# A change to a kernel

A Trainium2 kernel in raw Bass. Each change is traced through the code before it is run; then its result is given, and at the end why.

## The inputs

From the reference program:

~~~python
D_MODEL = 1024
BATCH = 1
SEQ = 1024
DEPTH = 1
GRID_W = 64
CTX_LEN = 256
RWKV_WIDTH = 512
RWKV_HEAD = 64
RWKV_HEADS = RWKV_WIDTH // RWKV_HEAD
DECAY_LORA = 32
AAA_LORA = 32
GATE_LORA = 96
DIFF_WIDTH = D_MODEL - RWKV_WIDTH
DIFF_HEAD = 64
DIFF_HEADS = DIFF_WIDTH // (2 * DIFF_HEAD)
D_FF = 2816
CONV_W = 3
Q_BLOCK = 128
ROPE_THETA = 10000.0
NORM_EPS = 1e-6
LN_X_EPS = 64e-5
SUBLN_EPS = 1e-5
ATTN_SCALE = DIFF_HEAD ** -0.5
RWKV_SPLITS = (RWKV_WIDTH, 2 * RWKV_WIDTH, 3 * RWKV_WIDTH,
               3 * RWKV_WIDTH + DECAY_LORA, 3 * RWKV_WIDTH + DECAY_LORA + AAA_LORA)
RWKV_COLS = 3 * RWKV_WIDTH + DECAY_LORA + AAA_LORA + GATE_LORA
DIFF_QK = DIFF_HEADS * 2 * DIFF_HEAD
DIFF_V = DIFF_HEADS * 2 * DIFF_HEAD
IN_COLS = RWKV_COLS + 2 * DIFF_QK + DIFF_V
DEPTH_2 = 2
N_META = 16
N_MIXERS = 2
N_CONV_LAYERS = (DEPTH_2 + 1) // 2
N_GLA_LAYERS = DEPTH_2 // 2
DN_ALPHA = (2 * DEPTH_2) ** 0.25
DN_BETA = (8 * DEPTH_2) ** -0.25
LN_EPS = 1e-5
RMS_EPS = 1e-6
def setup_inputs(seed=0):
    out = dict(first_inputs(seed))
    for name, value in second_inputs(seed + 1).items():
        if name != "x":
            out[name + "_2"] = value
    return out
def setup_inputs(seed=0):
    import zlib
    import numpy as np
    out = dict(_drawn_inputs(seed))
    spreads = {}
    factors = {'g_pre_mix': 2.872,
     'g_post_mix': 3.077,
     'g_pre_ffn': 2.941,
     'g_post_ffn': 3.453,
     'w2_fwd': 7.788,
     'a0_fwd': 8.0,
     'w2_bwd': 8.0,
     'a0_bwd': 8.0,
     'ln_x_w': 5.985,
     'ln_x_b': 8.0,
     'lam_k1': 3.397,
     'lam_q2': 8.0,
     'subln_w': 4.074,
     'ffn_conv_b': 4.678,
     'conv_b_in_2': 8.0,
     'conv_b_dw_2': 8.0,
     'conv_norm_g_2': 8.0,
     'conv_norm_b_2': 8.0,
     'conv_b_out_2': 3.739,
     'gla_b_a_2': 8.0,
     'gla_norm_g_2': 8.0}
    for name, (base, spread) in spreads.items():
        noise = np.random.default_rng([zlib.crc32(name.encode()), seed]).standard_normal(out[name].shape)
        drawn = base * np.exp(spread * noise) if base else spread * noise
        out[name] = jnp.asarray(drawn.astype(out[name].dtype))
    for name, factor in factors.items():
        out[name] = (out[name] * factor).astype(out[name].dtype)
    return out
~~~

## The kernel

This version passes the check below. Parts that the changes do not touch are left out, as marked.

~~~python
from contextlib import ExitStack
from concourse import mybir
F32 = mybir.dt.float32
I32 = mybir.dt.int32
ALU = mybir.AluOpType
ACT = mybir.ActivationFunctionType
AX = mybir.AxisListType
P = 128
BANK = 512
D = 1024
KD = D // P
SEQ, CTX, META = 1024, 256, 16
RW, HEAD = 512, 64
LORA, GATE = 32, 96
# ... lines 15 to 18 left out
NT = SEQ // P
ALL = CTX + SEQ
# ... lines 21 to 25 left out
GK, GV = 128, 256
# ... lines 27 to 36 left out
    def then_inc(self, sem, by):
        return self
class Engine:
    def __init__(self, engine=None):
        self.e, self.covered = engine, {}
    def wait_ge(self, sem, value):
        if self.e is not None and self.covered.get(sem.name, 0) < value:
            self.covered[sem.name] = value
            self.e.wait_ge(sem, value)
# ... lines 46 to 51 left out
    def activation(self, out, in_, func, scale=1.0, bias=0.0, accum=None):
        if self.e is None:
            return Unissued()
        kw = {} if accum is None else {"accum_out": accum}
        return self.e.activation(out, in_, func, bias=bias, scale=scale, **kw)
# ... lines 57 to 60 left out
    def tt(self, out, a, b, op):
        return self.e.tensor_tensor(out, a, b, op) if self.e is not None else Unissued()
    def ts(self, out, a, s1, op0, s2=None, op1=None):
        if self.e is None:
            return Unissued()
        if op1 is None:
            return self.e.tensor_scalar(out, a, s1, None, op0)
        return self.e.tensor_scalar(out, a, s1, s2, op0, op1)
    def stt(self, out, a, s, b, op0, op1):
        return self.e.scalar_tensor_tensor(out, a, s, b, op0, op1) if self.e is not None else Unissued()
# ... lines 71 to 88 left out
    def select(self, out, in_, pattern, base, mult, op, fill=0.0):
# ... lines 90 to 93 left out
class Signal:
    def __init__(self, sem, by):
        self.sem, self.step, self.n, self.total, self.at = sem, by, 0, 0, {}
        self.numbered = False
    def tick(self, *key):
        self.n += self.step
        if key:
            self.note(*key)
        return self.sem, self.step
# ... lines 103 to 105 left out
    def by(self, *key):
        return self.sem, self.at[key] if self.numbered else self.at.get(key, 0)
    def now(self):
        return self.sem, self.n
    def final(self):
        return self.sem, self.total
# ... lines 112 to 118 left out
        self.turn, self.held, self.taken = -1, [None] * len(self.views), set()
    def take(self, *key):
        self.turn = (self.turn + 1) % len(self.views)
        before, self.held[self.turn] = self.held[self.turn], key
        assert key not in self.taken, key
# ... lines 124 to 126 left out
    def view(self, *key):
        return self.views[self.place.get(key, 0)]
    def end(self, key, *signals):
        self.ended[key] = signals
class Arena:
    def __init__(self, tensor, cols):
        self.t, self.at, self.cols = tensor, 0, cols
    def take(self, n, **shape):
        n0, self.at = self.at, self.at + n
        assert self.at <= self.cols, (self.at, self.cols)
        return self.view(n0, n, **shape)
    def view(self, at, n, **shape):
        v = self.t[:, at:at + n]
        if shape:
            names = list(shape)
            v = v.rearrange("p (" + " ".join(names) + " rest) -> p " + " ".join(names) + " rest", **shape)
        return v
class Stage:
    def __init__(self, k, name):
        self.t, self.v, self.s, self.g = (k.new_signal(f"{name}_{e}_done") for e in ("tensor", "vector", "scalar", "pool"))
    def ends(self):
        return [x.final() for x in (self.t, self.v, self.s, self.g)]
STAGES = ("opening", "heads", "softmax", "project", "scan", "scanout", "mix", "up", "down", "conformer", "gla")
class Kernel:
    def __init__(self, nc, io, ctx):
        self.nc, self.io, self.ctx = nc, io, ctx
        cols = 53200
        self.sb = Arena(ctx.enter_context(nc.sbuf_tensor("sbuf_all", [P, cols], F32)), cols)
# ... lines 155 to 158 left out
        self.bank = self.slots([self.ps[:, i * BANK:(i + 1) * BANK] for i in range(8)])
    def new_signal(self, name, by=1):
# ... lines 161 to 175 left out
def load_block(K, sy, key, w, c0, n, k0=0, k=KD):
# ... lines 177 to 182 left out
def open_block(K, eng, key, n, k=KD):
    eng.wait_ge(*K.dma(f"w{K.weights.place[key]}").by(*key))
    return block_view(K.weights.view(*key), n, k)
def open_bank(K, te, *key, ring=None):
    bank, ended = (ring or K.bank).take(*key)
    for s in ended:
        te.wait_ge(*s)
    return bank
# ... lines 191 to 194 left out
def parameter_groups(io):
# ... lines 196 to 200 left out
    for t in range(3):
        conv = io["rwkv_conv"]
# ... lines 203 to 215 left out
    sb, io = K.sb, K.io
    K.w_at = sb.at
    sb.take(3 * SLOT)
    K.weights = K.slots([sb.view(K.w_at + i * SLOT, SLOT) for i in range(3)])
    K.ident, K.ones = sb.take(P), sb.take(P)
    K.zero, K.spare = sb.view(42000, P), sb.view(42200, P * 7, m=7)
    K.staging = [sb.view(40000 + i * P, P) for i in range(7)]
    K.before_at = sb.at
    K.before, K.upto = sb.take(P), sb.take(P)
    K.later_at = sb.at
    K.later, K.from_ = sb.take(P), sb.take(P)
    K.level = {"upper": sb.take(P * 7, m=7), "lower": sb.take(P * 7, m=7)}
    K.heads = sb.take(P)
    K.groups = parameter_groups(io)
    total = sum(n for g in K.groups for _, _, n, _ in g)
    K.par = sb.take(total)
    K.col, K.par_at, K.group_at, at = {}, {}, [], 0
# ... lines 233 to 238 left out
    K.silu_c = sb.take(16).rearrange("p (k two) -> p k two", two=2)
    K.mod, K.modc = sb.take(48), sb.take(16)
    K.gs1, K.gs1c = sb.take(KD), sb.take(KD)
    K.hT_at = sb.at
    K.hT = sb.take(KD * ALL, k=KD)
    raw_at = 26200
    assert sb.at <= raw_at
    K.raw = sb.view(raw_at, 3 * 4 * D).rearrange("p (g i d) -> p g i d", g=3, i=4)
    K.raw_stat, K.raw_junk = sb.view(38500, 10), sb.view(38520, D)
    K.mod_row = [sb.view(43200 + i * 512, 512) for i in range(2)]
    K.silu_wide = sb.view(44300, KD * 32, k=KD)
    K.pick = sb.view(44560, 2)
    x = io["x"][0].rearrange("(i p) d -> p i d", p=P)
    cx = io["ctx"][0].rearrange("(i p) d -> p i d", p=P)
    K.row_groups = [(cx, 0, 2, 0), (x, 0, 4, CTX), (x, 4, 4, CTX + 512)]
# ... lines 254 to 260 left out
    for out, step, mult, op in ((K.before, 1, -1, ALU.is_gt), (K.upto, 1, -1, ALU.is_ge), (K.later, -1, 1, ALU.is_gt),
                                (K.from_, -1, 1, ALU.is_ge)):
# ... lines 263 to 278 left out
        for side, order in (("upper", K.before), ("lower", K.later)):
# ... lines 280 to 289 left out
    for _, ap, rows, width in K.groups[g]:
# ... lines 291 to 314 left out
    for g, (_, _, n, col) in enumerate(K.row_groups):
# ... lines 316 to 326 left out
def opening_vector(K, ve):
    O = K.opening
    V = O.v
# ... lines 330 to 359 left out
    def mod_turned(block):
        cols = slice(4 * block, 4 * block + 4)
# ... lines 362 to 367 left out
        _, _, n, col = K.row_groups[g]
# ... lines 369 to 403 left out
        bank = open_bank(K, te, "params", g)
# ... lines 405 to 407 left out
        bank = open_bank(K, te, "mod", block)
# ... lines 409 to 415 left out
        bank = open_bank(K, te, "mod_turned", block)
# ... lines 417 to 450 left out
    sb = K.sb
    K.yd_at = sb.at
    K.ydT = sb.take(4 * SEQ, h=4)
    K.q, K.k = sb.take(4 * SEQ, h=4), sb.take(4 * ALL, h=4)
    K.v = sb.take(10 * DIFF, i=10)
    at = sb.at
    K.cos, K.sin = sb.take(SEQ), sb.take(SEQ)
    K.rot = [sb.take(BANK), sb.take(BANK)]
    sb.at = at
    K.lam = sb.take(8)
    K.p0, K.p1 = [sb.take(ALL) for _ in range(3)], [sb.take(ALL) for _ in range(2)]
    K.pT = sb.take(ALL)
    K.stats = sb.take(4 * 16)
    K.ssq = sb.take(32)
    K.sq_junk = sb.take(P)
    K.o_rows = K.ydT.rearrange("p h (i e) -> p h i e", e=P)
    K.scores = [K.ps[:, 0:ALL], K.ps[:, ALL:2 * ALL]]
    K.turn_bank = {0: K.ps[:, 6 * BANK:7 * BANK], 4: K.ps[:, 7 * BANK:8 * BANK], 8: K.ps[:, 5 * BANK:5 * BANK + 256]}
    K.weigh_bank = K.ps[:, 5 * BANK + 256:5 * BANK + 384]
    K.score_done = K.new_signal("softmax_score_done")
    K.yd_dram = K.nc.dram_tensor("yd_spill", (P, 4, SEQ), F32).ap()
    sb.at = K.yd_at
# ... lines 473 to 500 left out
        bank = open_bank(K, te, "v", i)
# ... lines 502 to 538 left out
def heads_vector(K, ve):
# ... lines 540 to 542 left out
    def rope(n):
        ve.wait_ge(*K.dma("rope").final())
        for half in range(2):
            x, rot, cols = rope_views(K, n, half)
# ... lines 547 to 576 left out
        for part, (m, a, b) in SCORES.items():
# ... lines 578 to 584 left out
        for g, bank in K.turn_bank.items():
# ... lines 586 to 617 left out
    bank = open_bank(K, te, "yd", h, g)
# ... lines 619 to 627 left out
def softmax_vector(K, ve):
    A = K.softmax
    V = A.v
# ... lines 631 to 633 left out
    pair = lambda n: K.par[:, K.par_at[n]:K.par_at[n] + 2]
# ... lines 635 to 642 left out
        for part, written, col in TOPS:
# ... lines 644 to 680 left out
        h, step = (n - 12) // 8, (n - 12) % 8
# ... lines 682 to 699 left out
def softmax_scalar(K, se):
    A = K.softmax
    S = A.s
# ... lines 703 to 714 left out
        se.activation(to, K.scores[m], ACT.Exp, bias=s_[:, 6 + m:7 + m], accum=s_[:, 8 + m:9 + m]).then_inc(*S.tick("exp", n, m))
# ... lines 716 to 718 left out
        for g, bank in K.turn_bank.items():
# ... lines 720 to 728 left out
        se.activation(o, K.weigh_bank, ACT.Copy, scale=softmax_stats(K, n)[:, 10:11]).then_inc(*S.tick("weighed", n))
        se.wait_ge(*S.now())
        se.activation(K.sq_junk, o, ACT.Square, accum=K.ssq[:, h * NT + i:h * NT + i + 1]).then_inc(*S.tick("squared", n))
# ... lines 732 to 746 left out
    se.wait_ge(*A.v.final())
# ... lines 748 to 751 left out
LOWRANK = (("lconv", 0, 2 * LORA), ("gconv", 2 * LORA, GATE))
FIRST_SPAN = {"lconv": 0, "gconv": 1}
def project_memory(K):
    sb = K.sb
    K.vht = sb.take(20 * 256, i=20, j=4)
    K.wa, K.gl = sb.take(ALL), sb.take(SEQ)
    K.rkv = sb.take(8 * ALL, j=4, w=2)
    K.rk_pair = [K.rkv[:, 0], K.rkv[:, 1]]
# ... lines 760 to 765 stand in the diff
    K.reset = sb.view(K.before_at, 256)
    K.half_ident, K.minus_ident = sb.view(K.later_at, 64), sb.view(K.later_at + 64, 64)
    K.mod_acc = sb.view(at - 512, 512)
    K.rw_blocks = K.slots([K.weights.views[1], K.weights.views[0]])
    K.mod_blocks = K.slots(K.weights.views[2:3])
    K.rk_dram = K.nc.dram_tensor("rk_spill", (P, 2, 2, ALL), F32).ap()
def project_tensor(K, te):
    J, hT = K.project, K.hT
    def turn_values(j):
        te.wait_ge(*J.v.by("conv", 2, j))
        te.wait_ge(*J.g.by("constants"))
# ... lines 777 to 783 left out
    def mod_sum(block):
        te.wait_ge(*J.v.by("mod_products", block))
        bank = open_bank(K, te, "mod_sum", block)
# ... lines 787 to 793 left out
        bank = open_bank(K, te, name, s)
        product(te, bank[0:m, 0:b - a], lambda k: w[:, k, c0:c0 + m], lambda k: hT[:, k, a:b],
                KD).then_inc(*J.t.tick(name, s))
    K.bank.turn = -1
# ... lines 798 to 803 left out
    te.wait_ge(*K.softmax.s.final())
# ... lines 805 to 808 left out
    for n, (part, j) in enumerate(PROJECTED):
        if j == 0:
            w = open_project_block(K, te, ("rw", part), RW)
        for s, (a, b) in enumerate(RSPANS):
            bank = open_bank(K, te, "rw", part, j, s)
            product(te, bank[:, 0:b - a], lambda k: w[:, k, j * P:(j + 1) * P], lambda k: hT[:, k, a:b],
                    KD).then_inc(*J.t.tick("rw", part, j, s))
        if j == 3:
            K.rw_blocks.end(("rw", part), J.t.now())
        if 1 <= n <= 8:
# ... lines 819 to 824 stand in the diff
def project_scalar(K, se):
    J = K.project
    for s in (*K.softmax.ends(), K.dma("spill_yd").final()):
# ... lines 828 to 847 left out
    for n, (part, j) in enumerate(PROJECTED):
        raw_rows(P, "rw", part, j)
        if n == 1:
            se.wait_ge(*J.v.by("lowrank", "gconv"))
            wa, gl = K.wa[0:LORA, :], K.gl[0:GATE, :]
            se.activation(wa, wa, ACT.Tanh).then_inc(*J.s.tick())
# ... lines 854 to 859 stand in the diff
        ve.wait_ge(*s)
    def conv(dst, raw, taps, m, with_ctx, *key):
        pieces = ([(1, CTX, 0)] if with_ctx else []) + [(CTX + 2, SEQ, CTX if with_ctx else 0)]
        for at, n, to in pieces:
            out = dst[0:m, to:to + n]
            ve.wait_ge(*J.v.now())
            ve.ts(out, raw[0:m, at:at + n], taps[1], ALU.mult).then_inc(*J.v.tick())
            ve.wait_ge(*J.v.now())
            ve.stt(out, raw[0:m, at - 1:at - 1 + n], taps[0], out, ALU.mult, ALU.add).then_inc(*J.v.tick())
            ve.wait_ge(*J.v.now())
            ve.stt(out, raw[0:m, at + 1:at + 1 + n], taps[2], out, ALU.mult, ALU.add).then_inc(*J.v.tick(*key))
    def mod_products(block):
# ... lines 872 to 875 left out
        for k in range(KD):
            ck = K.silu_c[:, k, 0:1]
            ve.wait_ge(*J.v.now())
            if k == 0:
                ve.ts(K.mod_acc, w[:, k, :], ck, ALU.mult).then_inc(*J.v.tick())
            else:
                ve.stt(K.mod_acc, w[:, k, :], ck, K.mod_acc, ALU.mult, ALU.add).then_inc(*J.v.tick("mod_products", block))
        K.mod_blocks.end((block,), J.v.now())
    def mod_sum(block):
        cols = slice(4 * block, 4 * block + 4)
        ve.wait_ge(*J.t.by("mod_sum", block))
        ve.tt(K.mod[:, cols], K.bank.view("mod_sum", block)[:, 0:4], K.col["b_mod"][:, cols], ALU.add).then_inc(*J.v.tick())
# ... lines 888 to 893 left out
    for n, (part, j) in enumerate(PROJECTED):
# ... lines 895 to 897 left out
        ve.wait_ge(*J.s.by("raw", "rw", part, j))
        if part != 2 and j >= 2:
            ve.wait_ge(*J.t.by("values", 3, 16))
# ... lines 901 to 906 stand in the diff
    G = K.project.g
    for s in (*K.softmax.ends(), K.dma("spill_yd").final()):
        ge.wait_ge(*s)
    for raw in K.raws.views:
        for n in (0, CTX + 1, ALL + 2):
            ge.memset(raw[:, n:n + 1], 0.0).then_inc(*G.tick("pads"))
    for d, (strict, with_own) in enumerate(((K.before, K.upto), (K.later, K.from_))):
        for h, rows in enumerate(HALVES):
            for part, mask in enumerate((strict, with_own)):
                src = mask[rows, h * 64:(h + 1) * 64]
                ge.wait_ge(*G.now())
                ge.ts(K.chunk_mask[d][rows, part * 64:(part + 1) * 64], src, -1.0, ALU.mult).then_inc(*G.tick())
# ... lines 919 to 924 left out
    for h, rows in enumerate(HALVES):
# ... lines 926 to 929 left out
        ge.ts(K.minus_ident[rows, :], src, -1.0, ALU.mult).then_inc(*G.tick())
# ... lines 931 to 937 left out
def project_sync(K, sy):
# ... lines 939 to 961 left out
    sy.wait_ge(*K.project.t.by("rw", 0, 3, 2))
    lora = K.dma("lora")
    for d, n in enumerate(("fwd", "bwd")):
        sy.dma_start(K.lora[0:LORA, d, :], K.io[f"w2_{n}"][0]).then_inc(*lora.tick())
        sy.dma_start(K.lora[LORA:2 * LORA, d, :], K.io[f"a2_{n}"][0]).then_inc(*lora.tick())
    sy.dma_start(K.g2[0:GATE, :], K.io["g2"][0]).then_inc(*lora.tick())
    sy.wait_ge(*K.project.v.by("conv", 1, 3))
    sy.dma_start(K.rk_dram, K.rkv[:, 2:4]).then_inc(*K.dma("spill_rk").tick())
STREAMS = [(j, d) for j in range(4) for d in range(2)]
LANES = 4
NC, C = 20, 64
# ... lines 973 to 979 left out
PACE = 4200
HALF = ((0, 640), (640, 1280))
# ... lines 982 to 987 stand in the diff
    halves = lambda kind, s: [(kind, s, 0), (kind, s, 1)] if s >= 0 else []
    gone = lambda s: [("pass", 5 * s + 4, 3), ("state", 5 * s + 4, 2), ("kept", 5 * s + 4, 2)] if s >= 0 else []
    def step(engine, ns, name, *after):
        steps[name] = (engine, ns, after)
    for j in range(4):
        s = 2 * j - 1
        step("v", 1000, ("keys", j), *halves("removed", s), *halves("rates", s))
        step("s", 1270, ("key_squares", j), ("keys", j), *halves("key", s), *halves("bonus_terms", s))
# ... lines 996 to 1001 left out
    for s in streams:
# ... lines 1003 to 1008 left out
        for part in range(5):
# ... lines 1010 to 1014 left out
        for h in range(2):
# ... lines 1016 to 1025 left out
            step("v", 800, ("key", s, h), ("directed", s, h), ("exp_inverse", s, h), *gone(s - 2))
            step("v", 800, ("removed", s, h), ("exp_past", s, h), *(("key_scale", j, n) for n in range(3)))
            step("v", 700, ("bonus_terms", s, h), *halves("removed", s), *halves("directed", s))
        step("t", 1800, ("bonus", s), *halves("bonus_terms", s))
        step("v", 200, ("bonus_out", s), ("bonus", s))
    for gi in groups:
        s = GROUPS[gi][0]
        for pair in range(2):
# ... lines 1034 to 1040 stand in the diff
        step("v", 340, ("mirror", gi, 0), ("first", gi))
        for li in SCAN_LEVELS:
            last = li == SCAN_LEVELS[-1]
# ... lines 1044 to 1067 left out
def scan_orders():
    steps, hop = scan_steps(), {"t": 300, "v": 100, "s": 100}
    waiting, followers = {name: len(set(step[2])) for name, step in steps.items()}, {name: [] for name in steps}
    for name, (_, _, after) in steps.items():
        for x in set(after):
            followers[x].append(name)
    line = [name for name, n in waiting.items() if not n]
# ... lines 1075 to 1083 left out
        end = PACE * (4 * name[1] + name[2]) if name[0] == "pass" else PACE * 4 * len(GROUPS)
        due[name] = min([end, *(due[x] - hop[e] for x in followers[name])]) - ns
    ends, taken, turn_user = {}, [], {}
    free, orders, ready = {"t": 0, "v": 0, "s": 0}, {"t": [], "v": [], "s": []}, {"t": [], "v": [], "s": []}
    for name, n in waiting.items():
        if not n:
            ready[steps[name][0]].append((0, name))
    def earliest(at, name):
        if name[0] in EVACUATED:
            for out in taken[:len(taken) - 4 + SCAN_BANKS.get(name[0], 1)][-SCAN_BANKS.get(name[0], 1):] if len(taken) >= 4 else []:
                if out not in ends:
                    return None
                at = max(at, ends[out] + hop["v"])
        if name[0] in BUFFER_READ:
            user = turn_user.get((STREAMS[GROUPS[name[1]][0]][1], name[0], *name[2:]))
            if user is not None:
                if user not in ends:
# ... lines 1101 to 1106 stand in the diff
            choice = None
            for at, name in ready[e]:
                at = earliest(at, name)
# ... lines 1110 to 1117 left out
        ready[e] = [x for x in ready[e] if x[1] != name]
        end = ends[name] = free[e] = start + steps[name][1]
# ... lines 1120 to 1125 left out
        for x in followers[name]:
            waiting[x] -= 1
            if not waiting[x]:
# ... lines 1129 to 1131 left out
def scan_memory(K):
    sb = K.sb
    sb.at = K.w_at
    K.yacc = sb.take(16 * 256, i=16, j=4)
    K.kk = sb.take(ALL)
    K.lora = sb.take(2 * RW, d=2)
    K.g2 = sb.take(RW)
    K.state = [sb.take(C) for _ in range(2)]
    K.kept, K.used = sb.take(C), [sb.take(C) for _ in range(2)]
    K.bonus = sb.take(16 * 4, i=16)
    K.omka, K.rkh = sb.take(4), sb.take(4)
    K.key_norm = sb.take(20)
    K.gains = [sb.take(3 * NC) for _ in range(2)]
    K.turn_level = [[sb.take(4 * C, u=4) for _ in SCAN_LEVELS] for _ in range(2)]
    def lane_memory(*takes):
        a, t, de = (take() for take in takes)
        return {"A": a.rearrange("p (u x) -> p u x", u=4), "T": t.rearrange("p (u x) -> p u x", u=4), "DE": de,
# ... lines 1149 to 1154 stand in the diff
    K.work = [sb.take(ALL) for _ in range(4)]
    K.factors = [factor_memory()]
    assert sb.at <= K.hT_at + KD * ALL
    sb.at = K.rwkv_keep
    K.factors.append(factor_memory())
    big = lambda: sb.take(1024)
# ... lines 1161 to 1166 stand in the diff
    K.used_bank, K.state_bank = K.ps[:, 4 * BANK:4 * BANK + C], K.ps[:, 5 * BANK:5 * BANK + C]
    K.out_bank = K.slots([K.ps[:, i * BANK:i * BANK + 4 * C] for i in (6, 7)])
    K.order = scan_orders()
# ... lines 1170 to 1179 left out
def latest(*signals):
    return max(signals, key=lambda x: x[1])
def scan_start(K, eng):
# ... lines 1183 to 1197 stand in the diff
            bank = open_scan("key_norms", j)
            for c in range(10):
                done = te.matmul(bank[:, 2 * c:2 * c + 2], t1[:, c * P:(c + 1) * P], K.heads[:, 0:P:C])
            done.then_inc(*T.tick("key_norms", j))
        elif kind == "key_spread":
            j, n = at
            te.wait_ge(*V.by("key_inverse", j))
            bank = open_scan("key_spread", j, n)
            for i in range(4 if n < 2 else 2):
                for h, rows in enumerate(HALVES):
                    at0 = 8 * n + 2 * i + h
                    done = te.matmul(bank[rows, i * P:(i + 1) * P], K.key_norm[:, at0:at0 + 1].broadcast_to([P, C]), K.ident)
            done.then_inc(*T.tick("key_spread", j, n))
        elif kind == "gates":
            s, n = at
# ... lines 1213 to 1218 stand in the diff
                          K.wa[lo:lo + LORA, a:b]).then_inc(*T.tick("gates", s, lo, n))
        elif kind == "bonus":
            s, = at
            te.wait_ge(*latest(*(V.by("bonus_terms", s, h) for h in range(2))))
            bank = open_scan("bonus", s)
            for n in range(16):
                for rows in HALVES:
                    done = te.matmul(bank[rows, n:n + 1], lw[rows, n * C:(n + 1) * C], K.ones[rows, 0:1])
            done.then_inc(*T.tick("bonus", s))
        elif kind == "products":
            gi, pair = at
            s, _ = GROUPS[gi]
            kr, beta, key = K.factors[s % 2]
            chunks = group_chunks(gi)[2 * pair:2 * pair + 2]
            te.wait_ge(*latest(*(V.by(x, s, n // 10) for x in ("received", "beta", "key", "removed") for n in chunks)))
# ... lines 1234 to 1239 left out
            done.then_inc(*T.tick("products", gi, pair))
        elif kind == "turned":
            gi, pair = at
            s, _ = GROUPS[gi]
            j = STREAMS[s][0]
            kr, beta, key = K.factors[s % 2]
# ... lines 1246 to 1320 left out
        elif kind == "pass":
# ... lines 1322 to 1329 left out
            if has_output(gi):
                out, col = K.out_bank.view("out", gi), (n % 4) * C
                for rows in HALVES:
# ... lines 1333 to 1353 stand in the diff
            ve.ts(K.kk, K.rk_pair[j % 2][:, 1], K.col["k_k"][:, j:j + 1], ALU.mult).then_inc(*V.tick("keys", j))
        elif kind == "key_inverse":
            j, = at
            ve.wait_ge(*S.by("key_roots", j))
            ve.ts(K.key_norm, K.key_norm, 1e-12, ALU.max).then_inc(*V.tick())
            ve.wait_ge(*V.now())
            ve.recip(K.key_norm, K.key_norm).then_inc(*V.tick("key_inverse", j))
        elif kind == "key_scale":
# ... lines 1362 to 1370 stand in the diff
            cols = slice(256 * part, 256 * part + 256)
            ve.wait_ge(*S.by("gate_out", s, 0, 2))
            if s:
                ve.wait_ge(*latest(*(V.by(x, s - 1, h) for x in ("beta", "key") for h in range(2))))
            ve.scan(flip(cc[:, cols]), K.reset, flip(lw[:, cols])).then_inc(*V.tick("sums", s))
        elif kind == "middle":
# ... lines 1377 to 1381 left out
            ve.wait_ge(*V.by("sums", s))
            ve.copy(cmid, c3[:, :, C // 2]).then_inc(*V.tick())
            ve.copy(clast, c3[:, :, C - 1 if STREAMS[s][1] == 0 else 0]).then_inc(*V.tick("middle", s))
        elif kind == "gain":
            s, = at
            gains = K.gains[s % 2]
            cmid, clast, gain = gains[:, 0:NC], gains[:, NC:2 * NC], gains[:, 2 * NC:3 * NC]
            ve.wait_ge(*V.by("middle", s))
            ve.tt(gain, clast, cmid, ALU.subtract).then_inc(*V.tick())
            for to, frm in ((((0, 19), (1, 20)),) if STREAMS[s][1] == 0 else
                            (((1, 4), (0, 3)), ((0, 1), (19, 20)), ((5, 20), (4, 19)))):
                ve.wait_ge(*V.now())
                ve.tt(gain[:, to[0]:to[1]], gain[:, to[0]:to[1]], cmid[:, frm[0]:frm[1]], ALU.add).then_inc(*V.tick("gain", s))
# ... lines 1395 to 1421 left out
        elif kind == "received":
# ... lines 1423 to 1426 left out
            ve.tt(kr1, kr1, chunked(K.rk_pair[STREAMS[s][0] % 2][:, 0])[:, n], ALU.mult).then_inc(*V.tick("received", s, h))
        elif kind == "beta":
# ... lines 1429 to 1431 left out
            ve.wait_ge(*S.by("exp_inverse", s, h))
            ve.wait_ge(*V.by("rates", s, h))
            ve.tt(K.factors[s % 2][1][:, n], aa3[:, n], c3[:, n], ALU.mult).then_inc(*V.tick("beta", s, h))
        elif kind == "key":
# ... lines 1436 to 1438 left out
            ve.wait_ge(*S.by("exp_inverse", s, h))
            ve.wait_ge(*V.by("directed", s, h))
            ve.tt(K.factors[s % 2][2][:, n], t13[:, n], c3[:, n], ALU.mult).then_inc(*V.tick("key", s, h))
        elif kind == "removed":
# ... lines 1443 to 1445 left out
            ve.wait_ge(*S.by("exp_past", s, h))
            ve.wait_ge(*latest(*(V.by("key_scale", STREAMS[s][0], n) for n in range(3))))
            ve.tt(K.factors[s % 2][0][:, n, 0, :], lw3[:, n], kk3[:, n], ALU.mult).then_inc(*V.tick("removed", s, h))
        elif kind == "bonus_terms":
            s, h = at
# ... lines 1451 to 1457 stand in the diff
            j, d = STREAMS[s]
            got, out = K.scan_bank.view("bonus", s)[:, 0:16], K.bonus[:, :, j]
# ... lines 1460 to 1465 left out
            K.scan_bank.end(("bonus", s), V.now())
        elif kind == "mask":
# ... lines 1468 to 1473 stand in the diff
        elif kind == "first":
            gi, = at
            g = K.lanes[gi % LANES]
            d = STREAMS[GROUPS[gi][0]][1]
            ve.wait_ge(*latest(V.by("mask", gi, 0), V.by("mask", gi, 1)))
# ... lines 1479 to 1494 left out
        elif kind == "turn":
# ... lines 1496 to 1503 left out
            ve.predicated(K.turn_level[d][li - 1], K.half_level[d][:, li, :].bitcast(I32).unsqueeze(1).broadcast_to([P, 4, C]),
                          by_unit(K.scan_bank.view("level_y", gi, li)[:, 0:256])).then_inc(*V.tick("turn", gi, li))
            K.scan_bank.end(("level_y", gi, li), V.now())
        elif kind == "state":
            gi, ci = at
            s, n = GROUPS[gi][0], group_chunks(gi)[ci]
            gain = K.gains[s % 2][:, 2 * NC + n:2 * NC + n + 1]
            s_next = K.state[1 - ci % 2]
            ve.wait_ge(*T.by("pass", gi, ci))
            if first_chunk(gi, ci):
                ve.wait_ge(*S.by("exp_gain", s))
                ve.ts(s_next, K.state_bank, gain, ALU.mult).then_inc(*V.tick("state", gi, ci))
            else:
                ve.wait_ge(*S.by("kept", gi, ci))
                ve.stt(s_next, K.state_bank, gain, K.kept, ALU.mult, ALU.add).then_inc(*V.tick("state", gi, ci))
        elif kind == "put_out":
            gi, = at
            j, n0 = STREAMS[GROUPS[gi][0]][0], min(group_chunks(gi))
            dst = K.yacc[:, n0 - 4:n0, j, :]
            ve.wait_ge(*T.by("output", gi, 3))
            ve.wait_ge(*S.by("put_out", j))
# ... lines 1525 to 1536 stand in the diff
                se.wait_ge(*latest(*(V.by(x, 2 * j - 1, h) for x in ("key", "bonus_terms") for h in range(2))))
            se.wait_ge(*V.by("keys", j))
            se.activation(t1, K.kk, ACT.Square).then_inc(*S.tick("key_squares", j))
        elif kind == "key_roots":
            j, = at
# ... lines 1542 to 1549 stand in the diff
            a, b = SPANS[n]
            dst, bias = ((aa, "a0") if lo else (lw, "w0"))
# ... lines 1552 to 1561 stand in the diff
            se.wait_ge(*V.by("gain", s))
            se.activation(gain, gain, ACT.Exp, scale=-DECAY).then_inc(*S.tick("exp_gain", s))
        elif kind == "exp_centred":
# ... lines 1565 to 1568 left out
            se.wait_ge(*V.by("centre", s, h))
            se.activation(K.factors[s % 2][0][:, n, 1, :], c3[:, n], ACT.Exp, scale=-DECAY).then_inc(*S.tick("exp_centred", s, h))
        elif kind == "exp_inverse":
            s, h = at
            a, b = HALF[h]
            se.wait_ge(*V.by("past", s, h))
            se.wait_ge(*S.by("exp_centred", s, h))
            se.activation(cc[:, a:b], cc[:, a:b], ACT.Exp, scale=DECAY).then_inc(*S.tick("exp_inverse", s, h))
        elif kind == "exp_past":
            s, h = at
            a, b = HALF[h]
            se.wait_ge(*V.by("past", s, h))
            se.activation(lw[:, a:b], lw[:, a:b], ACT.Exp, scale=-DECAY).then_inc(*S.tick("exp_past", s, h))
        elif kind == "turned_out":
            gi, pair = at
            se.wait_ge(*T.by("turned", gi, pair))
# ... lines 1585 to 1643 left out
def scanout_pool(K, ge):
    Q = K.scanout
# ... lines 1646 to 1683 left out
def scanout_gated(K, ve, half):
    a, b = PIECES[half]
    Q, cols = K.scanout, slice(64 * a, 64 * b)
# ... lines 1687 to 1696 left out
def scanout_scalar(K, se):
    Q = K.scanout
# ... lines 1699 to 1721 left out
def scanout_tensor(K, te):
    Q = K.scanout
# ... lines 1724 to 1733 left out
def scanout_turn(K, te, half):
    Q = K.scanout
# ... lines 1736 to 1981 left out
def up_vector(K, ve):
# ... lines 1983 to 2008 left out
    def conv(p, half):
# ... lines 2010 to 2364 left out
def turn_h1(K, te, i):
    C = K.conf
# ... lines 2367 to 2377 left out
def conformer_tensor(K, te):
    C = K.conf
# ... lines 2380 to 2451 left out
    for at, i in enumerate(OUT_TILES):
        cols, m = row_tile(i)
# ... lines 2454 to 2488 left out
def conformer_vector(K, ve):
    C = K.conf
    V, conv = C.v, K.conv
# ... lines 2492 to 2548 left out
    def centre(n):
# ... lines 2550 to 2569 left out
    def turned(i):
        cols, m = (slice(0, META), META) if i == NT else (slice(META + i * P, META + (i + 1) * P), P)
# ... lines 2572 to 2614 left out
def conformer_scalar(K, se):
    C = K.conf
# ... lines 2617 to 2657 left out
    def sums(i):
# ... lines 2659 to 2684 left out
    def turned(at):
        i = OUT_TILES[at]
        cols, m = row_tile(i)
# ... lines 2688 to 2747 left out
def gla_schedule():
    steps = [("low_rank", 0), ("low_rank", 1), ("qk", 0, 0, 0), ("qk", 0, 0, 1), ("last_turn",), ("low_rank", 2)]
# ... lines 2750 to 2945 left out
def gla_vector(K, ve):
# ... lines 2947 to 2966 left out
    for kind, *at in K.gla_steps:
# ... lines 2968 to 2991 left out
        elif kind == "level":
            h, li = at
            mask = (K.level["upper"][:, li - 1, :] if li else K.ident).bitcast(I32)
# ... lines 2995 to 3069 left out
def gla_scalar(K, se):
# ... lines 3071 to 3080 left out
    for kind, *at in K.gla_steps:
# ... lines 3082 to 3099 left out
        elif kind == "qk":
            h, part, s = at
            a, b = SP2[s]
            dst, scale = ((K.gq, GK ** -0.5), (K.gk, 1.0))[part]
# ... lines 3104 to 3187 left out
def load_gla_block(K, sy, key):
    w_in = K.io["gla_w_in_2"][0]
    columns = {"low_rank": lambda: [(3072, 16)], "qk": lambda h: [(h * P, P), (512 + h * P, P)],
# ... lines 3191 to 3309 left out
def kernel(**inputs):
# ... lines 3311 to 3317 left out
    for name, a in given.items():
        arrays[f"in_{name}"] = a
        io[name] = nc.dram_tensor(f"in_{name}", a.shape, mybir.dt.from_np(a.dtype), kind="ExternalInput").ap()
    io["out"] = nc.dram_tensor("out_y", (1, SEQ, D), F32, kind="ExternalOutput").ap()
# ... lines 3322 to 3324 left out
~~~

## The check

Each version is built for the chip and then run in the instruction-level simulator with its race detector on. The run must end, and the outputs must be finite and agree with the reference within bounds. A version can fail by a data race, a semaphore race, a deadlock, NaN or inf, wrong values, a read of memory that it has not written, or a refusal by the build. The simulator fills memory that was never written with NaN and refuses most reads of bytes that still belong to an earlier tile. The race detector takes semaphore waits and drains, with what follows from them, as order. Queue order serves between TensorE's matmuls and transposes, except in the row-tile case below; on another engine it does not order a compute instruction's write after an earlier compute instruction's read, whatever the distance. It also counts as data races, when nothing orders them, two engines on one PSUM bank and 32-partition quadrant, reads included; two matmuls from different row tiles of one tiling mode into one bank and quadrant; and two Pool instructions in which different Q7 cores both read or both write the same 16 partitions, the cores being counted from each operand's start partition. A wait on an engine's compute instruction covers its earlier compute instructions. Most reads of SBUF or PSUM bytes last written under another tensor's name are refused, padding included.

## Change 1, to the kernel above

~~~diff
--- before.py
+++ after.py
@@ -760,6 +760,7 @@
     K.rwkv_keep = sb.at - 4 * ALL
     K.vfeats = K.rkv[:, 2:4].rearrange("p j w t -> p (j w) t")
     K.raws = K.slots([sb.take(ALL + 3) for _ in range(2)])
+    K.vht_end = sb.at
     at = K.rwkv_keep + 4 * ALL + 3 * LANE
     K.chunk_mask = [sb.view(at + 256 * d, 256) for d in range(2)]
     K.half_level = [sb.view(at + 512 + 384 * d, 384, m=6) for d in range(2)]
@@ -819,6 +820,8 @@
             mod_sum(3 + n)
         if 1 <= n <= 4:
             turn_values(n - 1)
+        if n in (9, 10):
+            scan_tensor_steps(K, te, EARLY_T[n - 9])
 def raw_columns(s):
     a, b = RSPANS[s]
     return slice((1, CTX + 2, CTX + 2 + 512)[s], (1, CTX + 2, CTX + 2 + 512)[s] + b - a)
@@ -854,6 +857,8 @@
             se.activation(gl, gl, ACT.Sigmoid).then_inc(*J.s.tick("tanh"))
         if 1 <= n <= 4:
             turn_values(n - 1)
+        if 8 <= n <= 10:
+            scan_scalar_steps(K, se, EARLY_S[n - 8])
 def project_vector(K, ve):
     J = K.project
     for s in (*K.softmax.ends(), K.dma("spill_yd").final()):
@@ -901,6 +906,8 @@
         dst = K.vfeats[:, j, :] if part == 2 else K.rkv[:, j, part, :]
         conv(dst, K.raws.view("rw", part, j), taps, P, True, "conv", part, j)
         K.raws.end(("rw", part, j), J.v.now())
+        if 8 <= n <= 10:
+            scan_vector_steps(K, ve, EARLY_V[n - 8])
         if n < 8:
             mod_products(4 + n)
 def project_pool(K, ge):
@@ -982,6 +989,20 @@
 SCAN_BANKS = {"gates": 2}
 EVACUATED = {"key_norms": "key_roots", "key_spread": "key_scale", "gates": "gate_out", "bonus": "bonus_out", "products": "mask", "turned": "turned_out", "level_y": "turn", "level_de": "de_out", "solve": "solve_out"}
 BUFFER_READ = {"first": ("level_de", 1), "turn": ("level_de",)}
+EARLY_T = ([("gates", 0, n) for n in range(3)] + [("key_norms", 0)], [("key_spread", 0, n) for n in range(3)])
+EARLY_S = ([("key_squares", 0)], [("key_roots", 0)] + [("gate_out", 0, lo, n) for lo in (0, LORA) for n in range(3)],
+           [("exp_gain", 0), ("exp_past", 0, 0), ("exp_past", 0, 1)])
+EARLY_V = ([("keys", 0)],
+           [("key_inverse", 0), *(("sums", 0, part) for part in range(5)), ("middle", 0), ("gain", 0)]
+           + [(kind, 0, h) for kind in ("centre", "past", "directed") for h in range(2)],
+           [*(("key_scale", 0, n) for n in range(3)), ("rates", 0, 0), ("rates", 0, 1)])
+EARLY = {name for part in (*EARLY_T, *EARLY_S, *EARLY_V) for name in part}
+EARLY_WORK = ("key_squares", "key_norms", "gate_out", "sums", "middle", "centre", "past", "directed", "rates", "received", "beta", "key",
+              "removed", "bonus_terms", "exp_centred", "exp_inverse", "exp_past")
+def scan_work(K, kind, n):
+    return K.early_work if n == 0 and kind in EARLY_WORK else K.work
+def scan_ring(K, *key):
+    return K.bank if key in EARLY or key[:2] == ("gates", 0) else K.scan_bank
 def scan_steps():
     steps = {}
     streams, groups = range(len(STREAMS)), range(len(GROUPS))
@@ -1034,7 +1055,8 @@
             parts = {n // 10 for n in group_chunks(gi)[2 * pair:2 * pair + 2]}
             factors = [(kind, s, h) for kind in ("received", "beta", "key", "removed") for h in parts]
             step("t", 870, ("products", gi, pair), *factors, *([("pass", gi - LANES, 3)] if gi >= LANES else []))
-            step("v", 700, ("mask", gi, pair), ("products", gi, pair))
+            step("v", 700, ("mask", gi, pair), ("products", gi, pair),
+                 *([(kind, 0, h) for kind in ("beta", "bonus_terms") for h in range(2)] if 0 < gi < LANES else []))
             step("t", 930, ("turned", gi, pair), ("mask", gi, pair))
             step("s", 610, ("turned_out", gi, pair), ("turned", gi, pair))
         step("v", 420, ("first", gi), ("mask", gi, 0), ("mask", gi, 1))
@@ -1101,6 +1123,15 @@
                     return None
                 at = max(at, ends[user] + hop["t"])
         return at
+    for name in line:
+        if name in EARLY:
+            ends[name] = 0
+            for x in followers[name]:
+                waiting[x] -= 1
+                if not waiting[x] and x not in EARLY:
+                    ready[steps[x][0]].append((0, x))
+    for e in ready:
+        ready[e] = [x for x in ready[e] if x[1] not in EARLY]
     while len(ends) < len(steps):
         best = None
         for e in "tvs":
@@ -1149,6 +1180,7 @@
                 "D": de[:, 0:256].rearrange("p (u x) -> p u x", u=4), "E": de[:, 256:512].rearrange("p (u x) -> p u x", u=4)}
     def factor_memory():
         return (sb.take(2 * ALL).rearrange("p (n two t) -> p n two t", two=2, t=C), sb.take(ALL, i=NC), sb.take(ALL, i=NC))
+    K.split_at = sb.at
     split = [sb.take(1024), sb.take(1024)]
     assert sb.at <= K.w_at + 3 * SLOT
     sb.at = K.hT_at
@@ -1161,6 +1193,7 @@
     K.lanes = [lane_memory(big, big, lambda: sb.take(512)) for _ in range(3)]
     sb.at += 2 * 256 + 2 * 384
     K.lanes.append(lane_memory(lambda: split[0], lambda: split[1], lambda: sb.take(512)))
+    K.early_work = [sb.view(c, ALL) for c in (K.vht_end, K.vht_end + ALL, K.vht_end + 2 * ALL, K.split_at)]
     K.first_inverse = [K.level["lower"][:, 2 * d:2 * d + 2, :].rearrange("p m (u x) -> p (m u) x", u=2) for d in range(2)]
     K.scan_bank = K.slots([K.ps[:, i * BANK:(i + 1) * BANK] for i in range(4)])
     K.scan_bank.ended = K.bank.ended
@@ -1183,15 +1216,16 @@
     for s in K.project.ends():
         eng.wait_ge(*s)
 def scan_tensor(K, te):
+    for n in range(4):
+        K.scan_bank.held[n] = K.bank.held[n]
+    scan_tensor_steps(K, te, K.order["t"])
+def scan_tensor_steps(K, te, order):
     N = K.scan
     T, V, S = N.t, N.v, N.s
-    lw, cc, t1, aa = K.work
-    te.wait_ge(*K.project.s.by("tanh"))
-    for n in range(4):
-        K.scan_bank.held[n] = K.bank.held[n]
     def open_scan(*key):
-        return open_bank(K, te, *key, ring=K.scan_bank)
-    for kind, *at in K.order["t"]:
+        return open_bank(K, te, *key, ring=scan_ring(K, *key))
+    for kind, *at in order:
+        lw, cc, t1, aa = scan_work(K, kind, at[0])
         if kind == "key_norms":
             j, = at
             te.wait_ge(*S.by("key_squares", j))
@@ -1213,6 +1247,7 @@
             j, d = STREAMS[s]
             a, b = SPANS[n]
             te.wait_ge(*K.dma("lora").final())
+            te.wait_ge(*K.project.s.by("tanh"))
             banks = [open_scan("gates", s, lo, n) for lo in (0, LORA)]
             for bank, lo in zip(banks, (0, LORA)):
                 te.matmul(bank[:, 0:b - a], K.lora[lo:lo + LORA, d, j * P:(j + 1) * P],
@@ -1333,21 +1368,27 @@
                     done = te.matmul(out[rows, col:col + C], g["A"][rows, ci, 64:128], used[rows], False, True)
                 done.then_inc(*T.tick("output", gi, ci))
 def scan_vector(K, ve):
+    scan_start(K, ve)
+    scan_vector_steps(K, ve, K.order["v"])
+def scan_vector_steps(K, ve, order):
     N = K.scan
     T, V, S, G = N.t, N.v, N.s, N.g
-    lw, cc, t1, aa = K.work
-    scan_start(K, ve)
     chunked = lambda x: x.rearrange("p (n t) -> p n t", t=C)
     buffer_user = {}
-    c3, lw3, t13, aa3, kk3 = (chunked(x) for x in (cc, lw, t1, aa, K.kk))
-    ve.ts(K.omka, K.col["k_a"], -1.0, ALU.mult, 1.0, ALU.add).then_inc(*V.tick())
-    ve.ts(K.rkh, K.col["r_k"], 0.5, ALU.mult).then_inc(*V.tick("columns"))
     def factors_free(s):
         if s >= 2:
             ve.wait_ge(*T.by("output", 5 * (s - 2) + 4, 3))
-    for kind, *at in K.order["v"]:
+    for kind, *at in order:
+        lw, cc, t1, aa = scan_work(K, kind, at[0])
+        c3, lw3, t13, aa3, kk3 = (chunked(x) for x in (cc, lw, t1, aa, K.kk))
         if kind == "keys":
             j, = at
+            if j == 0:
+                ve.wait_ge(*K.project.t.by("rw", 0, 3, 2))
+                ve.wait_ge(*K.project.v.by("conv", 1, 0))
+                ve.wait_ge(*K.project.g.by("constants"))
+                ve.ts(K.omka, K.col["k_a"], -1.0, ALU.mult, 1.0, ALU.add).then_inc(*V.tick())
+                ve.ts(K.rkh, K.col["r_k"], 0.5, ALU.mult).then_inc(*V.tick("columns"))
             if j >= 2:
                 ve.wait_ge(*K.dma(f"load_rk{j - 2}").final())
             ve.wait_ge(*V.now())
@@ -1362,9 +1403,10 @@
             j, n = at
             a, b = SPANS[n]
             ve.wait_ge(*T.by("key_spread", j, n))
-            ve.tt(K.kk[:, a:b], K.kk[:, a:b], K.scan_bank.view("key_spread", j, n)[:, 0:b - a],
+            ring = scan_ring(K, "key_spread", j, n)
+            ve.tt(K.kk[:, a:b], K.kk[:, a:b], ring.view("key_spread", j, n)[:, 0:b - a],
                   ALU.mult).then_inc(*V.tick("key_scale", j, n))
-            K.scan_bank.end(("key_spread", j, n), V.now())
+            ring.end(("key_spread", j, n), V.now())
         elif kind == "sums":
             s, part = at
             flip = (lambda ap: ap) if STREAMS[s][1] == 0 else (lambda ap: ap[:, ::-1])
@@ -1451,7 +1493,7 @@
             j = STREAMS[s][0]
             cols, rows = slice(512 * h, 512 * h + 512), slice(CTX + 512 * h, CTX + 512 * h + 512)
             ve.wait_ge(*latest(*(V.by(x, s, i) for x in ("removed", "directed") for i in range(2))))
-            ve.stt(lw[:, cols], t1[:, rows], K.rkh[:, j:j + 1], K.rk_pair[j % 2][:, 0, rows], ALU.mult,
+            ve.stt(K.work[0][:, cols], t1[:, rows], K.rkh[:, j:j + 1], K.rk_pair[j % 2][:, 0, rows], ALU.mult,
                    ALU.mult).then_inc(*V.tick("bonus_terms", s, h))
         elif kind == "bonus_out":
             s, = at
@@ -1468,6 +1510,8 @@
             gi, pair = at
             g, mask = K.lanes[gi % LANES], K.chunk_mask[STREAMS[GROUPS[gi][0]][1]]
             ve.wait_ge(*T.by("products", gi, pair))
+            if 0 < gi < LANES:
+                ve.wait_ge(*latest(*(V.by(x, 0, h) for x in ("beta", "key", "removed", "bonus_terms") for h in range(2))))
             ve.tt(g["A"][:, 2 * pair:2 * pair + 2, :], K.scan_bank.view("products", gi, pair).rearrange("p (u x) -> p u x", u=2),
                   mask.unsqueeze(1).broadcast_to([P, 2, 256]), ALU.mult).then_inc(*V.tick("mask", gi, pair))
             K.scan_bank.end(("products", gi, pair), V.now())
@@ -1525,12 +1569,14 @@
             ve.tt(dst, dst, by_unit(K.out_bank.view("out", gi)), ALU.add).then_inc(*V.tick())
             K.out_bank.end(("out", gi), V.now())
 def scan_scalar(K, se):
+    se.wait_ge(*K.project.t.final())
+    scan_scalar_steps(K, se, K.order["s"])
+def scan_scalar_steps(K, se, order):
     N = K.scan
     T, V, S = N.t, N.v, N.s
-    lw, cc, t1, aa = K.work
-    se.wait_ge(*K.project.t.final())
-    c3 = cc.rearrange("p (n t) -> p n t", t=C)
-    for kind, *at in K.order["s"]:
+    for kind, *at in order:
+        lw, cc, t1, aa = scan_work(K, kind, at[0])
+        c3 = cc.rearrange("p (n t) -> p n t", t=C)
         if kind == "key_squares":
             j, = at
             if j:
@@ -1542,8 +1588,9 @@
             se.wait_ge(*T.by("key_norms", j))
             if j:
                 se.wait_ge(*T.by("key_spread", j - 1, 2))
-            se.activation(K.key_norm, K.scan_bank.view("key_norms", j)[:, 0:20], ACT.Sqrt).then_inc(*S.tick("key_roots", j))
-            K.scan_bank.end(("key_norms", j), S.now())
+            ring = scan_ring(K, "key_norms", j)
+            se.activation(K.key_norm, ring.view("key_norms", j)[:, 0:20], ACT.Sqrt).then_inc(*S.tick("key_roots", j))
+            ring.end(("key_norms", j), S.now())
         elif kind == "gate_out":
             s, lo, n = at
             j, d = STREAMS[s]
@@ -1552,10 +1599,13 @@
             if s:
                 se.wait_ge(*T.by("bonus", s - 1))
                 se.wait_ge(*latest(V.by("beta", s - 1, 0), V.by("beta", s - 1, 1)))
+            else:
+                se.wait_ge(*K.project.v.by("mod_products", 11))
+            ring = scan_ring(K, "gates", s, lo, n)
             se.wait_ge(*T.by("gates", s, lo, n))
-            se.activation(dst[:, a:b], K.scan_bank.view("gates", s, lo, n)[:, 0:b - a], ACT.Sigmoid,
+            se.activation(dst[:, a:b], ring.view("gates", s, lo, n)[:, 0:b - a], ACT.Sigmoid,
                           bias=K.col[f"{bias}_{'bwd' if d else 'fwd'}"][:, j:j + 1]).then_inc(*S.tick("gate_out", s, lo, n))
-            K.scan_bank.end(("gates", s, lo, n), S.now())
+            ring.end(("gates", s, lo, n), S.now())
         elif kind == "exp_gain":
             s, = at
             gain = K.gains[s % 2][:, 2 * NC:3 * NC]
~~~

### Trace

1. Hunks in order.
- `K.vht_end = sb.at`, taken after `K.raws`.
- `project_tensor`, `project_scalar` and `project_vector` run early scan steps at n = 8 to 10.
- New `EARLY_*` lists, plus `scan_work` and `scan_ring`.
- `mask` gets extra schedule edges for gi 1 to 3.
- `scan_orders` pre-ends the early names.
- `K.split_at` and `K.early_work` are added.
- The scan functions split into a start part and a `_steps` part; `tanh`, `columns` and `omka` move.
- `bonus_terms` writes `K.work[0]`.
- `mask` gets a wait on four kinds.
- Evacuations use `ring`, and stream 0 `gate_out` waits for `mod_products` 11.

2. Where does `early_work` lie? Take offsets from `rwkv_keep + 4*ALL`. `raws` holds 2*1283 = 2566 columns, so the views cover 2566-3846, 3846-5126 and 5126-6406. Three lanes of 1024+1024+512 = 2560 make 7680, matching `3 * LANE` and the later 1280-column skip. `mod_acc` is `at - 512` = 7168-7680 and the masks start at 7680. No project buffer is hit. The project scalar and vector engines begin with `softmax.ends()` and `spill_yd`, so older readers are ordered.

3. The fourth view is at `split_at`: 1280 of the 2048 split columns, holding `aa`. Before it stand 4096+1280+1024+512+128+192+64+8+20+120 = 7444 columns plus `turn_level` (512 per level). With SLOT 4096 (its line is left out) and at least two levels, the view starts in weight view 2, used by `mod_blocks`. The last reader is `mod_products(11)` at vector n = 7. `se.wait_ge(*K.project.v.by("mod_products", 11))` orders the write.

4. `kk`, `omka`, `key_norm`, `gains` and `lora` lie in weight view 1. `keys` waits on `("rw", 0, 3, 2)`, the same point after which sync overwrites that view with `lora`. Whether part 1 uses view 0 depends on the omitted low-rank block opening, but the existing `lora` load needs that mapping. Later scalar writes to `key_norm` follow `keys` through `key_squares` and `key_norms`. Closed.

5. Which part is projected at n = 8? `turn_values(n - 1)` needs part 2 first, and `spill_rk` waits only for `conv(1, 3)` though it reads both r and k, so part 1 is last. Thus `conv(1, 0)` is n = 8, which `keys(0)` awaits.

6. Engine order by hand.
- n = 8: vector `conv(1,0)`, `keys`; scalar raw rows, `key_squares` after `keys`.
- n = 9: tensor rw(1,1), gates, `key_norms`; scalar raw rows, `key_roots`, six `gate_out`; vector conv, `key_inverse`, `sums`, the rest.
- n = 10: tensor `key_spread` after `key_inverse`; vector `key_scale`; scalar `exp_gain`, `exp_past`.

Each printed wait points to an earlier or same-turn step with no return path.

7. Banks: tensor n = 9 opens three rw, six gates and one `key_norms`, ten on eight. The last two reuse rw(1,1,0) and rw(1,1,1), evacuated by scalar raw rows before its early steps. Counting from `mod_sum` 11, `gates(0,0,2)` reuses that bank. The vector's `mod_sum` call falls within the left-out top of its loop; it must run by n = 9, and no code follows the loop. Its exact turn is unseen.

8. Ring identity: `open_scan("gates", s, lo, n)` uses a four-part key that is not in `EARLY`, but `key[:2] == ("gates", 0)` catches it. Norm and spread keys are in `EARLY`. Readers select the same ring, and both rings share `ended`. `scan_tensor` copies `held` for banks 0 to 3 after the early work. Banks 4 to 7 may hold early results; `pass` comes after products, whose inputs depend on `gate_out`, `key_roots` and `key_scale`.

9. The Trainium skill's PSUM page states that two engines on one bank and quadrant collide, reads included. In the early ring each reuse passes through `open_bank`, which waits for the evacuating engine. Closed by `te.wait_ge(*s)`.

10. Does any stream 0 step mix the two work sets? `key_squares`, `key_norms`, `gate_out`, `sums` through `removed` and the exponentials `exp_centred`, `exp_inverse` and `exp_past` are in `EARLY_WORK`. `gain` and `exp_gain` use `K.gains`. `bonus_terms` reads early `t1` and writes `K.work[0]`; tensor `bonus` is absent from `EARLY_WORK`, so it reads `K.work[0]`. `K.work` overlays `hT`; vector `scan_start` and scalar `project.t.final()` order writes after its readers.

11. Lanes 1, 2 and 3 overwrite early work. The mask for gi 1 to 3 waits for both halves of beta, key, removed and bonus_terms. These are the last early readers: exponentials precede beta and removed, and received uses factors. T and DE of a lane are written after its masks. The storage is safe.

12. Can that wait point forward on its own engine? The schedule edge is only `("beta", "bonus_terms")`. Bonus needs both removed halves. For gi = 1, chunks 4 to 7, products asks only for half 0, so `key(0,1)` is not a predecessor of `mask(1,0)`. With numbered signals, a `key(0,1)` issued later would make the vector wait on itself for ever.

13. Does the order place it so? `key(0,1)` becomes ready with `exp_inverse(0,1)`, as `beta(0,1)` does. Its first consumer among products is gi 2, pair 1, so its due time is later. `mask(1,0)` also awaits products, tensor hops and group 0's evacuations, leaving vector slots in which ready work can run. The selection rule is left out. A rough timeline puts first-half factors near 4 us and `mask(1,0)` near 8 us, with about 2.2 us of required second-half work plus group 0 masks between. The gap is tight and not decided by the printed lines.

14. The pre-ending loop: early names get `ends[name] = 0`, followers are counted down, and early names are purged from `ready`. Non-early followers enter once, and the loop to `len(steps)` still closes. `tanh` is now awaited in gates, its reader; `columns` precedes directed through `keys`.

15. Weighing: the storage, banks and early waits close. One schedule-dependent risk remains, the missing key edge, whose failure would be a hang. The riskiest new access is the lane overwrite, closed by the four-kind wait in `mask`, provided `key(0,1)` is issued first. A pass is forecast by a narrow margin, with a hang as the alternative.

Verdict before the run: it passes the check (chance of passing: 57 in 100).

### Result

The version deadlocked.

~~~text
DeadlockException: Deadlock detected!
simulate(): machine quiescent with 55 timeline(s) still parked — deadlock:
  core 0 I-129: parked on SemWait { wait: SyncWait { sync_type: semaphore, id: 117, ant_name: Some("scan_vector_done"), wait_mode: sem_ge_imm, wait_value: Some(164), wait_reg: None }, receive_overhead_ns: 0 }
  core 0 I-16797: parked on SemWait { wait: SyncWait { sync_type: semaphore, id: 117, ant_name: Some("scan_vector_done"), wait_mode: sem_ge_imm, wait_value: Some(43), wait_reg: None }, receive_overhead_ns: 7 }
  core 0 I-23465: parked on SemWait { wait: SyncWait { sync_type: semaphore, id: 116, ant_name: Some("scan_tensor_done"), wait_mode: sem_ge_imm, wait_value: Some(18), wait_reg: None }, receive_overhead_ns: 8 }
[cut]
~~~

## Trying a fix

Step 12's missing `key(0,1)` edge: `I-16797`, awaiting `scan_vector_done` 43, is likely vector's `mask(1,0)` awaiting its own later `key`; `I-23465`, awaiting `scan_tensor_done` 18, and `I-129`, awaiting vector 164, are likely starved. The list is cut. The schedule edge must match the wait.

~~~diff
--- before.py
+++ after.py
@@ -1057,5 +1057,5 @@
             step("t", 870, ("products", gi, pair), *factors, *([("pass", gi - LANES, 3)] if gi >= LANES else []))
             step("v", 700, ("mask", gi, pair), ("products", gi, pair),
-                 *([(kind, 0, h) for kind in ("beta", "bonus_terms") for h in range(2)] if 0 < gi < LANES else []))
+                 *([(kind, 0, h) for kind in ("beta", "key", "bonus_terms") for h in range(2)] if 0 < gi < LANES else []))
             step("t", 930, ("turned", gi, pair), ("mask", gi, pair))
             step("s", 610, ("turned_out", gi, pair), ("turned", gi, pair))
~~~

The order now issues both `key` halves before each mask of groups 1 to 3, so no vector wait points forward; `removed` already precedes `bonus_terms`. No key step depends on a mask, so the edge adds no cycle, space or tick. The protective wait stays. The remaining risk is a race or stale read hidden behind the deadlock, notably in left-out readers or writers of the early buffers. Chance of passing: 77 in 100.

The patched version passed the check.

The pass confirms that the missing `key` edge was the deadlock; the parks' steps stay a guess. The patched version, not run on a chip, cures it, giving up only a placing of `key(0,1)` after those masks, which their wait could never meet. "No key step depends on a mask" is too wide: from stream 2 on, `*gone(s - 2)` puts a `pass`, and so masks, first. The new edge names only stream 0's `key`, so it still closes no cycle. Adding `*halves("key", s)` to `bonus_terms` would also imply the edge, but it was not tried, and it would order every stream where only stream 0 needs it.

## Why change 1 failed

The rule comes from the code: `scan_orders` may put a vector step anywhere its edges in `scan_steps` allow, so a wait on another scan step is sure to be met only if that step is a listed or implied predecessor, or is fixed earlier in another way, as the early steps are. On the same engine a step placed behind its waiter hangs; on another engine the two orders can close a cycle. Before the change `mask` had no wait on its own engine's steps, because stream 0's work did not lie in the lanes' memory.

A chip would hang too: the Trainium skill's PSUM page makes the VectorE queue strict FIFO.

The trace in hindsight. Step 12 found the missing edge and step 13 then let it go: "The gap is tight and not decided by the printed lines". Its times of 4 us and 8 us were estimates that no printed line gives. The mismatch needed no timeline: the wait named a step that no printed edge put first.

The printed due rule also speaks against the forecast, if the left-out choice follows it. `end = PACE * (4 * name[1] + name[2])` bounds group 1's first pass by 16800 and group 2's by 33600. The mask leads to the former; among the products, the trace itself first finds `key(0,1)` needed at gi 2, pair 1, so its due time through them is far later. Other followers may tighten it.

Step 11's "The storage is safe" covers only where the wait can be met. Step 15 forecast a pass by a narrow margin, although nothing printed secured the order that a pass needed. The bank count in step 7 and the column sum in step 3 recount correctly.

To carry over. When a change adds a semaphore wait to a step whose place in an in-order queue is computed from a dependency list, compare the two lists name by name: for the wait to be sure to be met, each awaited step, on this engine or another, must be a listed or implied predecessor, or be fixed earlier in another way.
